# A change to a kernel

A Trainium2 kernel in raw Bass. Each change is traced through the code before it is run; then its result is given, and at the end why.

## The inputs

From the reference program:

~~~python
D_MODEL = 1024
BATCH = 1
SEQ = 256
DEPTH = 2
GRID_W = 64
Q_BLOCK = 128
EPS = 1e-6
MIN_FORGET = 1e-20
A_HEADS = 6
A_KV_HEADS = 2
A_GROUP = A_HEADS // A_KV_HEADS
A_HEAD_DIM = 64
A_AXIS_DIM = A_HEAD_DIM // 2
ROPE_THETA = 10000.0
A_WIDTH = A_HEADS * A_HEAD_DIM
A_KV_WIDTH = A_KV_HEADS * A_HEAD_DIM
B_HEADS = 4
B_HEAD_DIM = 48
B_V_DIM = 2 * B_HEAD_DIM
B_QK_WIDTH = B_HEADS * 2 * B_HEAD_DIM
B_WIDTH = B_HEADS * B_V_DIM
C_HEADS = 4
C_KEY_DIM = 64
C_VAL_DIM = 64
C_KEY_WIDTH = C_HEADS * C_KEY_DIM
C_VAL_WIDTH = C_HEADS * C_VAL_DIM
C_CHUNK = 16
D_MIX = A_WIDTH + B_WIDTH + C_VAL_WIDTH
IN_SPLITS = (A_WIDTH, A_KV_WIDTH, A_KV_WIDTH,
             B_QK_WIDTH, B_QK_WIDTH, B_WIDTH,
             C_KEY_WIDTH, C_KEY_WIDTH, C_KEY_WIDTH, C_VAL_WIDTH, C_VAL_WIDTH)
IN_COLS = A_WIDTH + 2 * A_KV_WIDTH + 2 * B_QK_WIDTH + B_WIDTH + 3 * C_KEY_WIDTH + 2 * C_VAL_WIDTH
D_FF = 2816
CONV_W = 3
MIX_WIDTH = D_MODEL
GROUP_WIDTH = MIX_WIDTH // 4
MIX_HEAD_DIM = 64
def setup_inputs(seed=0):
    out = dict(first_inputs(seed))
    for name, value in second_inputs(seed + 1).items():
        if name != "x":
            out[name + "_2"] = value
    return out
def setup_inputs(seed=0):
    import zlib
    import numpy as np
    out = dict(_drawn_inputs(seed))
    spreads = {}
    factors = {'a_q_norm': 8.0,
     'a_k_norm': 8.0,
     'b_q_norm': 3.301,
     'b_k_norm': 3.329,
     'b_sub_norm': 3.078,
     'c_out_norm': 4.299,
     'conv_b': 2.855,
     'mla_q_norm_2': 8.0,
     'mla_kv_norm_2': 7.128,
     'cf_dw_b_2': 4.908,
     'cf_ln_g_2': 7.369,
     'cf_ln_b_2': 7.287,
     'swa_sinks_2': 8.0,
     'mix_norm_g_2': 5.044}
    for name, (base, spread) in spreads.items():
        noise = np.random.default_rng([zlib.crc32(name.encode()), seed]).standard_normal(out[name].shape)
        drawn = base * np.exp(spread * noise) if base else spread * noise
        out[name] = __import__('jax').numpy.asarray(drawn.astype(out[name].dtype))
    for name, factor in factors.items():
        out[name] = (out[name] * factor).astype(out[name].dtype)
    return out
~~~

## The kernel

This version passes the check below. Parts that the changes do not touch are left out, as marked.

~~~python
import math
from contextlib import ExitStack
import numpy as np
import concourse.bass as bass
from concourse import mybir
from concourse.alu_op_type import AluOpType as ALU
F32 = mybir.dt.float32
F32R = mybir.dt.float32r
I32 = mybir.dt.int32
U32 = mybir.dt.uint32
ACT = mybir.ActivationFunctionType
AX = mybir.AxisListType
P = 128
SEQ = 256
TT = SEQ // P
D = 1024
DC = D // P
# ... lines 18 to 23 left out
A_HEADS, A_KV, A_DIM = 6, 2, 64
B_HEADS, B_DIM = 4, 48
B_V = 2 * B_DIM
C_HEADS, C_DIM = 4, 64
# ... lines 28 to 37 left out
M_QK = M_NOPE + M_ROPE
CF_K = 31
S_HEADS, S_KV, S_DIM, WINDOW = 4, 2, 64, 128
PH, NK, TOPK = 8, 128, 16
LEVELS = [1, 2, 4, 8, 16, 32, 64]
SLOTS = 4
class Chain:
    def __init__(self, sem):
        self.sem, self.n = sem, 0
# ... lines 47 to 50 left out
class Kernel:
    def __init__(self, nc, ctx, ins, out):
        self.nc, self.ctx, self.ins, self.out = nc, ctx, ins, out
        self.sems = {}
        self.x = self.sb("x", [P, TT, D], F32)
        self.hT_hi = self.sb("hT_hi", [P, DC, SEQ], F32R)
        self.hT_lo = self.sb("hT_lo", [P, DC, SEQ], F32R)
        self.raw = self.sb("w_raw", [P, SLOTS, D], F32)
        self.w_hi = self.sb("w_hi", [P, SLOTS, 512], F32R)
        self.w_lo = self.sb("w_lo", [P, SLOTS, 512], F32R)
        self.ident = self.sb("ident", [P, P], F32)
        self.iota = self.sb("iota", [P, NK], F32)
        self.sem_names = ([f"raw{i}_in" for i in range(SLOTS)] + ["w_hi_done", "w_lo_done", "w_used"])
        for n in self.sem_names:
            self.sem(n)
        self.restart()
    def sb(self, name, shape, dt, ctx=None):
        return (ctx or self.ctx).enter_context(self.nc.sbuf_tensor(name, shape, dt))
    def ps(self, name, shape, ctx):
        return ctx.enter_context(self.nc.psum_tensor(name, shape, F32))
    def sem(self, name):
        if name not in self.sems:
            self.sems[name] = self.ctx.enter_context(self.nc.semaphore(name))
        return self.sems[name]
    def restart(self):
        self.half = 0
        self.ahead = 0
# ... lines 78 to 89 left out
        for q, (src, width) in enumerate(pieces):
            self.load_piece(sp, self.half // 2 + q, src, width)
    def load_piece(self, sp, p, src, width=512, rep=0):
        if p >= SLOTS:
            sp.wait_ge(self.sem("w_lo_done"), 2 * (p - SLOTS + 1) + 2 * SLOTS * rep)
        dst = self.raw[:, p % SLOTS, 0:2 * width]
        sp.dma_start(dst, src).then_inc(self.sem(f"raw{p % SLOTS}_in"), 16)
# ... lines 97 to 110 left out
    def row_half(self, pe, k, c, banks, width=512, rep=0):
        pe.wait_ge(self.sem("w_lo_done"), k + 1 + 2 * SLOTS * rep)
        hi, lo = self.w_hi[:, k % SLOTS, 0:width], self.w_lo[:, k % SLOTS, 0:width]
        for t in range(TT):
            cols = slice(t * P, (t + 1) * P)
            self.nc.tensor.matmul(banks[t], self.hT_hi[:, c, cols], hi, start=(c == 0), stop=False)
            self.nc.tensor.matmul(banks[t], self.hT_hi[:, c, cols], lo, start=False, stop=False)
            last = self.nc.tensor.matmul(banks[t], self.hT_lo[:, c, cols], hi, start=False, stop=(c == DC - 1))
        last.then_inc(self.sem("w_used"), 1)
    def col_half(self, pe, k, bank, rep=0):
        pe.wait_ge(self.sem("w_lo_done"), k + 1 + 2 * SLOTS * rep)
        for j in range(4):
# ... lines 123 to 127 left out
            last = self.nc.tensor.matmul(bank, lo, self.hT_hi[:, c, :], start=False, stop=(c == DC - 1))
        last.then_inc(self.sem("w_used"), 1)
    def out_half(self, pe, k, act_hi, act_lo, acc, h, start, stop, rep=0):
        pe.wait_ge(self.sem("w_lo_done"), k + 1 + 2 * SLOTS * rep)
        hi, lo = self.w_hi[:, k % SLOTS, :], self.w_lo[:, k % SLOTS, :]
        for t in range(TT):
            cols = slice(t * P, (t + 1) * P)
# ... lines 135 to 137 left out
            last = self.nc.tensor.matmul(bank, act_lo[:, cols], hi, start=False, stop=stop)
        last.then_inc(self.sem("w_used"), 1)
# ... lines 140 to 143 left out
def bcast_mid(ap, n):
    v = ap.unsqueeze(len(ap.shape) - 1)
    return v.to_broadcast([*ap.shape[:-1], n, ap.shape[-1]])
def bcast_last(ap, n):
    return ap.unsqueeze(len(ap.shape)).to_broadcast([*ap.shape, n])
def rms_rows(K, src, dst, ctx, name, sync=None):
# ... lines 150 to 170 left out
def transpose_split(K, src, gain, ctx, name, sync=None):
    nc = K.nc
    ps = K.ps(f"{name}_ps", [P, DC, 512], ctx)
    turned, hi_done = K.sem(f"{name}_turned"), K.sem(f"{name}_hi_done")
    with nc.Block() as block:
# ... lines 176 to 185 left out
        def _(act):
            for c in range(DC):
                act.wait_ge(turned, c + 1)
                g = 1.0 if gain is None else gain[:, c:c + 1]
                nc.scalar.activation(K.hT_hi[:, c, :], ps[:, c, 0:SEQ], ACT.Copy,
                                     scale=g).then_inc(hi_done, 1)
# ... lines 192 to 202 left out
def project(K, ctx, name, blocks, rows_dst, tiles, cols_dst, after=(), also=None):
# ... lines 204 to 275 left out
    K.ahead = len(after)
def gated_loop(K, ctx, name, n_tiles, n_up, unroll, up_src, down_src, gate_dve, act_in, mult_by, acc):
# ... lines 278 to 285 left out
    up = K.ps(f"{name}_up", [P, 2, n_up, 512], ctx)
# ... lines 287 to 291 left out
    pre_done, gelu_done, act_done, hi_done, lo_done = (
        K.sem(f"{name}_{s}_done") for s in ("pre", "gelu", "act", "hi", "lo"))
# ... lines 294 to 303 left out
    with nc.Block() as block:
# ... lines 305 to 317 left out
        def _(act):
            def gelu(j, n):
# ... lines 320 to 324 left out
                nc.scalar.activation(ge[:, b, :], act_in(up, b), ACT.Gelu).then_inc(gelu_done, 1)
# ... lines 326 to 343 left out
        def _(dve):
# ... lines 345 to 348 left out
            def multiply(j, n):
                b = j % 2
                dve.wait_ge(gelu_done, j + 1 + unroll * n)
                nc.vector.tensor_tensor(ac[:, b, :], ge[:, b, :], mult_by(up, b, j + unroll * n),
                                        ALU.mult).then_inc(act_done, 1)
# ... lines 354 to 393 left out
    K.ahead = 0
def attention(K, ctx, name, groups, probs):
# ... lines 396 to 408 left out
    with nc.Block() as block:
# ... lines 410 to 445 left out
        def _(act):
            for g, gr in enumerate(groups):
# ... lines 448 to 450 left out
                src, scale = (s_ps, gr["scale"]) if gr["bias"] is None else (s_sb, 1.0)
# ... lines 452 to 465 left out
                    nc.vector.tensor_scalar(low[:, g, :], top[:, g, :], -gr["scale"], None,
                                            ALU.mult).then_inc(max_done, 1)
# ... lines 468 to 472 left out
                        ins = nc.vector.scalar_tensor_tensor(s_sb[:, g % 3, u, :], s_ps[:, g % 3, u, :], gr["scale"],
                                                             gr["bias"], ALU.mult, ALU.add)
                else:
                    ins = nc.vector.scalar_tensor_tensor(s_sb[:, g % 3], s_ps[:, g % 3], gr["scale"],
                                                         gr["bias"], ALU.mult, ALU.add)
# ... lines 478 to 508 left out
def turn_heads(K, ctx, name, sources, dst):
    nc = K.nc
    ps = K.ps(f"{name}_ps", [P, 4, 2, SEQ], ctx)
# ... lines 512 to 515 left out
    with nc.Block() as block:
# ... lines 517 to 533 left out
        def _(dve):
            for g in range(1, groups, 2):
                dve.wait_ge(turned, g + 1)
                m = min(2, n - 2 * g)
                nc.vector.tensor_copy(dst[0:d, 2 * g:2 * g + m, :], ps[0:d, g % 4, 0:m]).then_inc(out_odd, 1)
# ... lines 539 to 592 left out
def mixer_a(K, rows, gains, cos_sin, mix):
    nc = K.nc
    nh = A_HEADS + A_KV
    with ExitStack() as ctx:
# ... lines 597 to 615 left out
        for t in range(TT):
            for h in range(0, A_HEADS, 2):
                hs = (h, h + 1)
                groups.append(dict(
                    t=t, q=[T[:, i, t * P:(t + 1) * P] for i in hs],
                    k=[T[:, A_HEADS + i // (A_HEADS // A_KV), :] for i in hs],
                    scale=A_DIM ** -0.5, bias=None, sink=None, mix=None,
# ... lines 623 to 633 left out
def mixer_b(K, rows, c0, gains, g0, lam_rows, lconst, alibi, mix):
# ... lines 635 to 637 left out
    with ExitStack() as ctx:
# ... lines 639 to 665 left out
        with ExitStack() as c2:
# ... lines 667 to 670 left out
            for t in range(TT):
                for h in range(B_HEADS):
                    groups.append(dict(
                        t=t, q=[T[:, 2 * h + u, t * P:(t + 1) * P] for u in range(2)],
                        k=[T[:, 2 * B_HEADS + 2 * h + u, :] for u in range(2)],
                        scale=B_DIM ** -0.5, bias=alibi[:, t, h, :], sink=None, mix=nlam,
# ... lines 677 to 684 left out
def mixer_c(K, cols, rows, c0, gains, logits, lb_weights, masks, mix):
    nc = K.nc
    HT = C_HEADS * C_DIM // P
    with ExitStack() as ctx:
        sb = lambda n, s, d=F32: K.sb(n, s, d, ctx)
# ... lines 690 to 705 left out
        S = {n: K.sem(f"c_{n}") for n in ("lb1", "lb2", "sig", "f", "ln", "exp", "X", "upd", "prod", "copied", "out", "diag")}
# ... lines 707 to 709 left out
        with nc.Block() as block:
            @block.vector
            def _(dve):
                K.dve.link(dve, nc.vector.tensor_reduce(mx[:, 0:HT], lg, AX.X, ALU.max))
                nc.vector.tensor_tensor(v3(pr), lg, bcast_last(mx[:, 0:HT], L), ALU.subtract).then_inc(S["lb1"], 1)
# ... lines 715 to 735 left out
            def _(act):
                act.wait_ge(S["lb1"], 1)
                nc.scalar.activation(m2, pr, ACT.Exp).then_inc(S["lb2"], 1)
                nc.scalar.activation(E[:, 0].rearrange("p a h s -> p (a h s)"),
                                     cols[:, HT:3 * HT, :].rearrange("p a s -> p (a s)"), ACT.Sigmoid).then_inc(S["sig"], 1)
# ... lines 741 to 832 left out
        with ExitStack() as c2:
            o = K.ps("c_out", [P, TT, 512], c2)
            with nc.Block() as block:
                @block.tensor
                def _(pe):
                    for t in range(TT):
                        for h in range(C_HEADS):
                            v = lambda c: rows[:, c, c0 + h * C_DIM:c0 + (h + 1) * C_DIM]
                            dst = o[:, t, h * C_DIM:(h + 1) * C_DIM]
# ... lines 842 to 848 left out
        dst = mix[:, :, D - C_HEADS * C_DIM:D]
# ... lines 850 to 854 left out
def first_layer(K, l):
    nc, I = K.nc, K.ins
    with ExitStack() as ctx:
        cols = K.sb("p1_cols", [P, 104 + 4], F32, ctx)
        lconst = K.sb("p1_consts", [P, 4], F32, ctx)
        loads, cols_in = K.sem("small_in"), K.sem("cols_in")
        with ExitStack() as c1:
            gains = K.sb("p1_rows", [P, I["rows1"].shape[1]], F32, c1)
            rows = K.sb("row_products", [P, TT, ROW1_W], F32, c1)
            chans = K.sb("col_products", [P, COL1[1] // P, SEQ], F32, c1)
            cos_sin = K.sb("axial_cos_sin", [P, 2, TT, 256], F32, c1)
            alibi = K.sb("alibi", [P, TT, B_HEADS, SEQ], F32, c1)
            masks = K.sb("scan_masks", [P, 1 + len(LEVELS), P], U32, c1)
            mix = K.sb("mixed", [P, TT, D], F32, c1)
            blocks, c = [], 0
            for b, (_, w) in enumerate(ROW1):
                blocks.append((layer_row(I[f"w_in_r{b}"], l), w, c))
                c += w
            tiles = layer_row(I["w_in_c"], l)
# ... lines 874 to 877 left out
            def small(sp):
                sp.dma_start(cols[:], layer_row(I["cols1"], l)).then_inc(cols_in, 16)
                K.prefetch(sp, first_pieces(blocks, tiles))
                for dst, src in ((gains[:], layer_vec(I["rows1"], l).partition_broadcast(P)),
                                 (lconst[:], layer_vec(I["lconst"], l).partition_broadcast(P)),
                                 (cos_sin[:], I["cos_sin"]), (alibi[:], I["alibi"]), (masks[:], I["masks"])):
                    sp.dma_start(dst, src).then_inc(loads, 16)
                sp.wait_ge(cols_in, 16)
            with ExitStack() as c2:
                rms_rows(K, K.x, mix, c2, "norm1", small)
                K.ahead = SLOTS
                transpose_split(K, mix, cols[:, 0:DC], c2, "turn1")
            with ExitStack() as c2:
                project(K, c2, "in1", blocks, rows, tiles, chans, first_pieces(out_blocks, None), (loads, 5 * 16))
# ... lines 892 to 898 left out
            mixer_c(K, chans, rows, 1792, gains[:, gc:gl], cols[:, 104:108], lconst[:, 2:4], masks, mix)
# ... lines 900 to 907 left out
        with ExitStack() as c1:
            h = K.sb("ffn_in", [P, TT, D], F32, c1)
            with ExitStack() as c2:
                rms_rows(K, K.x, h, c2, "norm2")
                transpose_split(K, h, cols[:, DC:2 * DC], c2, "turn3")
        with ExitStack() as c1:
            acc = K.ps("ffn_acc", [P, TT, 2, 512], c1)
            cv = K.sb("ffn_conv", [P, 2, SEQ], F32, c1)
            taps = cols[:, 16:104].rearrange("p (i q) -> p i q", q=4)
            tap_done = [K.sem(f"ffn_tap{q}_done") for q in range(2)]
            def conv(dve, up, b, i, done):
                g = up[:, b, 0, 0:SEQ]
# ... lines 920 to 928 left out
            gated_loop(K, c1, "ffn", FT, 2, 4,
                       up_src, down_src,
                       conv, lambda up, b: cv[:, b, :], lambda up, b, i: up[:, b, 1, 0:SEQ], acc)
# ... lines 932 to 941 left out
def rotary_table(K, positions, inv_freq, table):
# ... lines 943 to 949 left out
    with ExitStack() as ctx:
# ... lines 951 to 955 left out
        with nc.Block() as block:
# ... lines 957 to 961 left out
            def _(dve):
                link = lambda ins: K.dve.link(dve, ins)
                V = nc.vector
                dve.wait_ge(loads, 32)
                link(V.tensor_copy(pos[:], pos_i[:]))
                for t in range(TT):
                    ins = V.tensor_scalar(ang[:, 1, t, :], inv[:], pos[:, t:t + 1], None, ALU.mult)
                link(ins)
                link(V.tensor_scalar(k[:, 0], ang[:, 1], 1.0 / (2 * math.pi), MAGIC, ALU.mult, ALU.add))
                link(V.tensor_scalar(k[:, 1], k[:, 0], MAGIC, None, ALU.subtract))
                link(V.scalar_tensor_tensor(r[:, 0], k[:, 1], -C1, ang[:, 1], ALU.mult, ALU.add))
                link(V.scalar_tensor_tensor(ang[:, 0], k[:, 1], -C2, r[:, 0], ALU.mult, ALU.add))
                link(V.scalar_tensor_tensor(r[:, 1], k[:, 1], -C3, ang[:, 0], ALU.mult, ALU.add))
                link(V.tensor_scalar(r[:, 0], r[:, 1], math.pi / 2, None, ALU.add))
                link(V.tensor_scalar(k[:, 0], r[:, 0], math.pi, -2 * math.pi, ALU.is_gt, ALU.mult))
                link(V.tensor_tensor(r[:, 0], r[:, 0], k[:, 0], ALU.add))
                V.tensor_scalar(r[:], r[:], EDGE, -EDGE, ALU.min, ALU.max).then_inc(ready, 1)
                dve.wait_ge(ready, 2)
                for c in range(2):
                    for h in range(M_HEADS):
                        V.tensor_copy(table[:, c].rearrange("p (t h) w -> p t h w", t=TT)[:, :, h, :], sc[:, c])
# ... lines 983 to 986 left out
def layer_norm(K, name, src, dst, gain, bias, width):
# ... lines 988 to 990 left out
    with ExitStack() as ctx:
# ... lines 992 to 995 left out
        with nc.Block() as block:
            @block.vector
            def _(dve):
# ... lines 999 to 1008 left out
                for t in range(TT):
                    ins = nc.vector.tensor_scalar(dst[:, t], src[:, t], mv[:, t, 0:1], rt[:, t:t + 1],
                                                  ALU.subtract, ALU.mult)
                K.dve.link(dve, ins)
                for t in range(TT):
                    ins = nc.vector.tensor_tensor(dst[:, t], dst[:, t], gain, ALU.mult)
                K.dve.link(dve, ins)
                for t in range(TT):
                    nc.vector.tensor_tensor(dst[:, t], dst[:, t], bias, ALU.add)
# ... lines 1018 to 1021 left out
def convolutions(K, chans, cols, mix, cf_gain, cf_bias):
    nc = K.nc
    sig, turned, done = K.sem("cf_sigmoid"), K.sem("conv_turned"), K.sem("conv_done")
    with ExitStack() as ctx:
# ... lines 1026 to 1029 left out
        with ExitStack() as c2:
            ps = K.ps("conv_ps", [P, TT, 4, P], c2)
            with nc.Block() as block:
# ... lines 1033 to 1036 left out
                def _(dve):
# ... lines 1038 to 1040 left out
                    tap = lambda c, j: (cols[:, 3 * c + j:3 * c + j + 1] if c < 2 else
                                        cols[:, 6 + CF_K * (c - 2) + j:7 + CF_K * (c - 2) + j])
                    width = lambda c: 3 if c < 2 else CF_K
                    for c in range(4):
                        b = 0.0 if c < 2 else cols[:, 6 + 2 * CF_K + c - 2:7 + 2 * CF_K + c - 2]
# ... lines 1046 to 1070 left out
def mixer_attention(K, rows, gains, table, mix, mb, wb, w_uq, w_ukv):
    nc = K.nc
    SW = M_QR + M_KVR + M_ROPE
    with ExitStack() as ctx:
# ... lines 1075 to 1077 left out
        with ExitStack() as c2:
# ... lines 1079 to 1094 left out
            with ExitStack() as c3:
                ps = K.ps("m_up", [P, 2, TT, 512], c3)
                with nc.Block() as block:
                    @block.tensor
                    def _(pe):
                        for t in range(TT):
                            cs = slice(t * P, (t + 1) * P)
# ... lines 1102 to 1121 left out
            with nc.Block() as block:
# ... lines 1123 to 1127 left out
                def _(dve):
                    for t in range(TT):
                        hs = slice(t * M_HEADS, (t + 1) * M_HEADS)
                        nc.vector.tensor_copy(k2[:, hs, 0:M_NOPE],
                                              kv[:, t, 0:M_HEADS * M_NOPE].rearrange("p (h e) -> p h e", h=M_HEADS))
                        nc.vector.tensor_copy(k2[:, hs, M_NOPE:M_QK],
                                              bcast_mid(kpe[:, t].rearrange("p s w -> p (s w)"), M_HEADS))
# ... lines 1135 to 1142 left out
        for t in range(TT):
            cs = slice(t * P, (t + 1) * P)
            for h in range(0, M_HEADS, 2):
                v = lambda i: (lambda c: kv[:, c, 256 + i * M_V:256 + (i + 1) * M_V])
                groups.append(dict(t=t, q=[TM[:, i, cs] for i in (h, h + 1)], k=[TM[:, M_HEADS + i, :] for i in (h, h + 1)],
                                   scale=M_QK ** -0.5, bias=mb[:, t, :], sink=None, mix=None,
                                   v=[v(i) for i in (h, h + 1)], out=[o[:, t, i * M_V:(i + 1) * M_V] for i in (h, h + 1)]))
            for j in range(S_KV):
# ... lines 1151 to 1153 left out
                groups.append(dict(t=t, q=[TS[:, i, cs] for i in hs], k=[TS[:, S_HEADS + j, :]] * 2,
                                   scale=S_DIM ** -0.5, bias=wb[:, t, 2 * j:2 * j + 2, :], sink=sinks[:, 2 * j:2 * j + 2],
                                   mix=None, v=[vs, vs], out=[o[:, t, 256 + i * S_DIM:256 + (i + 1) * S_DIM] for i in hs]))
        attention(K, ctx, "m_att", groups, sums)
        with nc.Block() as block:
            @block.vector
            def _(dve):
                for t in range(TT):
                    for half, c0 in enumerate((256, 768)):
                        r = sums[:, 4 * t + 2 * half:4 * t + 2 * half + 2, :].rearrange("p a b -> p (a b)")
                        nc.vector.tensor_tensor(mix[:, t, c0:c0 + 256].rearrange("p (h w) -> p h w", h=4),
                                                o[:, t, 256 * half:256 * half + 256].rearrange("p (h w) -> p h w", h=4),
                                                bcast_last(r, 64), ALU.mult)
HALF = NK // 2
BODY = 4
def passes(eng, body, peel_last=False):
    body(0)
    with eng.Fori(1, HALF // BODY - peel_last) as n:
        body(n)
    if peel_last:
        body(HALF // BODY - 1)
def is_first(n):
    return isinstance(n, int) and n == 0
def tile_of(buf, i, part=slice(None)):
    if isinstance(i, int):
# ... lines 1179 to 1187 stand in the diff
        self.ahead = K.ahead
    def take_banks(self, ctx):
        self.up = self.K.ps(f"{self.name}_up", [P, 2, 512], ctx)
    def sync(self, sp):
        K, k0 = self.K, self.k0
        def body(n):
            for j in range(self.ahead if is_first(n) else 0, BODY):
                K.load_piece(sp, k0 // 2 + j, self.src(BODY * n + j), rep=n)
        passes(sp, body)
        for q, (src, width) in enumerate(self.next):
            K.load_piece(sp, k0 // 2 + HALF + q, src, width)
    def scalar(self, act):
        K, k0 = self.K, self.k0
# ... lines 1201 to 1208 stand in the diff
                    K.split_hi(act, k0 + 2 * j + h, rep=n)
                if j > 0 or not is_first(n):
                    gelu(j - 1, n)
        passes(act, body)
        gelu(BODY - 1, rounds - 1)
    def tensor_tile(self, pe, j, n):
        if j >= 2 or not is_first(n):
            pe.wait_ge(self.gelu_done, j - 1 + BODY * n)
        for h in range(2):
# ... lines 1218 to 1223 stand in the diff
class DownPhase:
    def __init__(self, K, ctx, name, act_buf, src, next_pieces, acc, bufs, start, stop):
        self.K, self.act_buf, self.src, self.next, self.acc = K, act_buf, src, next_pieces, acc
        self.hi, self.lo = bufs
        self.k0, self.start, self.stop = K.half, start, stop
        self.hi_done, self.lo_done = K.sem(f"{name}_hi_done"), K.sem(f"{name}_lo_done")
        self.ahead = K.ahead
    sync = UpPhase.sync
    split_lo = UpPhase.split_lo
    end = UpPhase.end
    def scalar(self, act):
        K, k0 = self.K, self.k0
        def body(n):
            for j in range(BODY):
                if j >= 2 or not is_first(n):
                    act.wait_ge(K.sem("w_used"), k0 + 2 * j - 2 + 2 * SLOTS * n)
                K.nc.scalar.activation(self.hi[:, j % 2, :], tile_of(self.act_buf, j + BODY * n),
                                       ACT.Copy).then_inc(self.hi_done, 1)
                for h in range(2):
                    K.split_hi(act, k0 + 2 * j + h, rep=n)
        passes(act, body)
    def act_lo(self, dve, j, n):
        dve.wait_ge(self.hi_done, j + 1 + BODY * n)
        self.K.nc.vector.tensor_tensor(self.lo[:, j % 2, :], tile_of(self.act_buf, j + BODY * n),
                                       self.hi[:, j % 2, :].bitcast(F32), ALU.subtract).then_inc(self.lo_done, 1)
    def tensor_tile(self, pe, j, n):
        pe.wait_ge(self.lo_done, j + 1 + BODY * n)
        last = isinstance(n, int) and n == HALF // BODY - 1 and j == BODY - 1
        for h in range(2):
            self.K.out_half(pe, self.k0 + 2 * j + h, self.hi[:, j % 2, :], self.lo[:, j % 2, :], self.acc, h,
# ... lines 1254 to 1314 stand in the diff
    with K.nc.Block() as block:
        @block.sync
        def _(sp):
            phase.sync(sp)
        @block.scalar
        def _(act):
            phase.scalar(act)
# ... lines 1322 to 1328 stand in the diff
                for j in range(BODY):
                    if down:
                        phase.act_lo(dve, j, n)
# ... lines 1332 to 1341 stand in the diff
                for j in range(BODY):
                    if gates:
                        gates.tensor(pe, j, n)
# ... lines 1345 to 1351 stand in the diff
    HP = 2 * PH
    NEG_MAX = -3.0e38
    HK = PH * TOPK
    V = nc.vector
    with ExitStack() as ctx:
        sb = lambda n, s, d=F32: K.sb(n, s, d, ctx)
        sc = sb("key_scores", [P, TT, HP, NK])
        top = sb("top_scores", [P, TT, HP, TOPK])
        topi = sb("top_index", [P, TT, HP, TOPK], U32)
        topf = sb("top_index_f", [P, TT, HP, TOPK])
        best = sb("best_scores", [P, TT, PH, TOPK])
        bj = sb("best_index", [P, TT, PH, TOPK], U32)
        part = sb("best_part", [P, TT, 2, HK], U32)
        partf = sb("best_part_f", [P, TT, 2, HK])
        res = sb("chosen_rows", [P, TT, 3, HK])
        sm = sb("gate_sums", [P, TT, PH])
        loads, exp_done = K.sem("keys_in"), K.sem("gate_exp")
        scored, copied = K.sem("keys_scored"), K.sem("keys_copied")
        with ExitStack() as c2:
            keys = K.sb("sub_keys", [P, HP, NK], F32, c2)
            ps = K.ps("key_scores_ps", [P, TT, HP // 4, 4, NK], c2)
# ... lines 1373 to 1391 left out
        K.half_filled = 0
        def fill(dve):
            if K.half_filled < 2 * HALF:
                K.split_lo(dve, phase.k0 + K.half_filled)
# ... lines 1396 to 1401 left out
        with ExitStack() as c2:
            phase.take_banks(c2)
            rest = K.sb("scores_rest", [P, 2, NK], F32, c2)
# ... lines 1405 to 1407 left out
            with nc.Block() as block:
                @block.sync
                def _(sp):
                    phase.sync(sp)
                @block.tensor
                def _(pe):
                    passes(pe, lambda n: [phase.tensor_tile(pe, j, n) for j in range(BODY)])
                def top16(dve, jobs):
                    for src, spare, v, i in jobs:
                        ins = V.max(v[:, 0:8], src)
                    link(dve, ins)
                    for src, spare, v, i in jobs:
                        V.max_index(i[:, 0:8], v[:, 0:8], src)
                        ins = V.match_replace(spare, v[:, 0:8], src, NEG_MAX)
                    link(dve, ins)
                    for src, spare, v, i in jobs:
                        ins = V.max(v[:, 8:16], spare)
                    link(dve, ins)
                    for src, spare, v, i in jobs:
                        ins = V.max_index(i[:, 8:16], v[:, 8:16], spare)
                    return ins
                @block.vector
                def _(dve):
# ... lines 1431 to 1434 left out
                    K.dve.link(dve, V.tensor_copy(topf[:], topi[:]))
                    for t in range(TT):
                        tv = top[:, t].rearrange("p (h a) k -> p h a k", a=2)
                        for h in range(0, PH, 2):
                            for u in range(2):
                                ins = V.tensor_tensor(cand[:, u].rearrange("p (a b) -> p a b", a=TOPK),
                                                      bcast_last(tv[:, h + u, 0, :], TOPK),
                                                      bcast_mid(tv[:, h + u, 1, :], TOPK), ALU.add)
# ... lines 1443 to 1445 left out
                    for t in range(TT):
                        ins = V.tensor_tensor(res[:, t, 2, :].rearrange("p (h k) -> p h k", h=PH), best[:, t],
                                              bcast_last(best[:, t, :, 0], TOPK), ALU.subtract)
                    ins.then_inc(exp_done, 1)
                    for t in range(TT):
                        flat = bj[:, t].rearrange("p h k -> p (h k)")
                        V.tensor_scalar(part[:, t, 0, :], flat, 4, None, ALU.logical_shift_right)
                        ins = V.tensor_scalar(part[:, t, 1, :], flat, 15, None, ALU.bitwise_and)
                    link(dve, ins)
                    link(dve, V.tensor_copy(partf[:], part[:]))
                    for t in range(TT):
                        tf = topf[:, t].rearrange("p (h a) k -> p h a k", a=2)
                        for a in range(2):
                            link(dve, V.tensor_tensor(eq[:], bcast_last(partf[:, t, a, :], TOPK),
                                                      bcast_mid(iota16, HK), ALU.is_equal))
                            for h in range(PH):
                                e = eq[:, h * TOPK:(h + 1) * TOPK, :]
                                ins = V.tensor_tensor(e, e, bcast_mid(tf[:, h, a, :], TOPK), ALU.mult)
# ... lines 1464 to 1466 left out
                            link(dve, V.tensor_reduce(res[:, t, a, :], eq[:], AX.X, ALU.add))
                    while K.half_filled < 2 * HALF:
# ... lines 1469 to 1471 left out
                    for t in range(TT):
                        ins = V.tensor_reduce(sm[:, t, :], g4(t), AX.X, ALU.add)
                    link(dve, ins)
                    link(dve, V.reciprocal(sm[:], sm[:]))
                    for t in range(TT):
                        V.tensor_tensor(g4(t), g4(t), bcast_last(sm[:, t, :], TOPK), ALU.mult)
                @block.scalar
                def _(act):
                    phase.scalar(act)
                    act.wait_ge(exp_done, 1)
                    nc.scalar.activation(res[:, :, 2, :], res[:, :, 2, :], ACT.Exp).then_inc(exp_done, 1)
            phase.end()
        with ExitStack() as c2:
            turn_heads(K, c2, "chosen", [(lambda t, j=j: res[:, t, j, :]) for j in range(3)], chosen)
def second_layer(K, l, table):
    nc, I = K.nc, K.ins
# ... lines 1488 to 1493 left out
    u_src = lambda i0: (lambda i: piece(I["peer_u_c"], l, NK, i + i0))
    v_src = lambda i0: (lambda i: piece(I["peer_v"], l, NK, i + i0))
    ahead = lambda src: [(src(i), 512) for i in range(SLOTS)]
    with ExitStack() as c1:
        gains = K.sb("p2_rows", [P, I["rows2"].shape[1]], F32, c1)
        cols = K.sb("p2_cols", [P, I["cols2"].shape[2]], F32, c1)
        rows = K.sb("row_products2", [P, TT, ROW2_W], F32, c1)
        mix = K.sb("mixed2", [P, TT, D], F32, c1)
        mixn = K.sb("mixed2_normed", [P, TT, D], F32, c1)
        causal = K.sb("causal", [P, TT, SEQ], F32, c1)
        window = K.sb("window", [P, TT, S_HEADS, SEQ], F32, c1)
        w_uq = K.sb("m_w_uq", [P, 2, M_HEADS * M_QK], F32, c1)
        w_ukv = K.sb("m_w_ukv", [P, 512], F32, c1)
        with ExitStack() as c2:
            chans = K.sb("col_products2", [P, 10, SEQ], F32, c2)
            with ExitStack() as c3:
                def small(sp):
                    K.prefetch(sp, first_pieces(in_blocks, in_tiles))
                    for dst, src in ((cols[:], layer_row(I["cols2"], l)),
# ... lines 1513 to 1515 left out
                        sp.dma_start(dst, src).then_inc(loads, 16)
                transpose_split(K, K.x, None, c3, "turn4", small)
            K.ahead = SLOTS
# ... lines 1519 to 1521 left out
            convolutions(K, chans, cols, mix, gains[:, GA:GA + 256], gains[:, GA + 256:GA + 512])
# ... lines 1523 to 1528 left out
            project(K, c2, "out2", out_blocks, mix, None, None, first_pieces([], q_tiles))
        with nc.Block() as block:
            @block.vector
            def _(dve):
                nc.vector.scalar_tensor_tensor(mixn[:], K.x[:], ALPHA, mix[:], ALU.mult, ALU.add)
        g1 = GA + 512 + D
        layer_norm(K, "ln1", mixn, K.x, gains[:, g1:g1 + D], gains[:, g1 + D:g1 + 2 * D], D)
    with ExitStack() as c1:
        chosen = K.sb("chosen", [P, 3, SEQ], F32, c1)
        act = [K.sb("expert_act0", [P, HALF, SEQ], F32, c1)]
        with ExitStack() as c2:
            transpose_split(K, K.x, None, c2, "turn6")
        with ExitStack() as c2:
            qT = K.sb("peer_qT", [P, 2 * PH, SEQ], F32, c2)
            with ExitStack() as c3:
                project(K, c3, "peer_q", [], None, q_tiles, qT, ahead(u_src(0)))
# ... lines 1545 to 1561 stand in the diff
                @block.vector
                def _(dve):
                    xv = K.x[:].rearrange("p t (h n) -> p t h n", h=2)
                    for t in range(TT):
                        nc.vector.scalar_tensor_tensor(xv[:, t], xv[:, t], ALPHA, acc[:, t], ALU.mult, ALU.add)
    with ExitStack() as c2:
        ln2 = K.sb("ln2_rows", [P, 2 * D], F32, c2)
        with nc.Block() as block:
            @block.sync
            def _(sp):
                sp.dma_start(ln2[:], layer_vec(I["ln2_rows"], l).partition_broadcast(P)).then_inc(late, 16)
                sp.wait_ge(late, 16)
        layer_norm(K, "ln2", K.x, K.x, ln2[:, 0:D], ln2[:, D:2 * D], D)
    K.clear()
def constants():
    f = np.float32
# ... lines 1578 to 1599 left out
    return {
        "causal": by_token(causal)[:, :, 0],
        "window": by_token(window),
        "iota": np.broadcast_to(np.arange(NK, dtype=f), (P, NK)),
# ... lines 1604 to 1618 left out
def layouts(a):
# ... lines 1620 to 1628 left out
    for b, (c0, w) in enumerate(ROW1):
# ... lines 1630 to 1641 left out
    for i, (c0, w) in enumerate(ROW2):
# ... lines 1643 to 1648 left out
    out["sub_keys"] = b["peer_sub_keys"].reshape(L, 2 * PH, NK, P).transpose(0, 3, 1, 2)
    out["peer_u_c"] = b["peer_u"].reshape(L, NK, NK, DC, P).transpose(0, 1, 4, 3, 2).reshape(L * NK, P, D)
    out["peer_v"] = b["peer_v"].reshape(L * NK, P, D)
    out["positions"] = b["positions"].reshape(TT, P).T
    return out
def build(nc, ins, out, layers=(True, True)):
    with ExitStack() as ctx:
        K = Kernel(nc, ctx, ins, out)
        first = K.sem("first_in")
        with nc.Block() as block:
            @block.sync
            def _(sp):
                sp.dma_start(K.x[:], ins["x"].rearrange("b (t p) d -> p (b t) d", p=P)).then_inc(first, 16)
                sp.dma_start(K.ident[:], ins["ident"]).then_inc(first, 16)
                sp.dma_start(K.iota[:], ins["iota"]).then_inc(first, 16)
# ... lines 1664 to 1686 left out
    arrays, ins = {}, {}
    for name, a in laid.items():
        arrays[f"in_{name}"] = np.ascontiguousarray(a)
        ins[name] = nc.dram_tensor(f"in_{name}", a.shape, mybir.dt.from_np(a.dtype), kind="ExternalInput").ap()
# ... lines 1691 to 1694 left out
~~~

## The check

Each version is built for the chip and then run in the instruction-level simulator with its race detector on. The run must end, and the outputs must be finite and agree with the reference within bounds. A version can fail by a data race, a semaphore race, a deadlock, NaN or inf, wrong values, a read of memory that it has not written, or a refusal by the build. The simulator fills memory that was never written with NaN and refuses most reads of bytes that still belong to an earlier tile.

## Change 1, to the kernel above

~~~diff
--- before.py
+++ after.py
@@ -1179,9 +1179,10 @@
         return buf[:, i, part]
     return buf[:, bass.ds(i, 1), part].rearrange("p a s -> p (a s)")
 class UpPhase:
-    def __init__(self, K, ctx, name, act_buf, src, next_pieces):
-        self.K, self.act_buf, self.src, self.next = K, act_buf, src, next_pieces
+    def __init__(self, K, ctx, name, act_buf, src, next_pieces, spare=None):
+        self.K, self.act_buf, self.src, self.next, self.spare = K, act_buf, src, next_pieces, spare
         self.k0, self.name = K.half, name
+        self.scaled = K.sem(f"{name}_scaled")
         if ctx is not None:
             self.take_banks(ctx)
         self.gelu_done = K.sem(f"{name}_gelu_done")
@@ -1201,8 +1202,13 @@
         rounds = HALF // BODY
         def gelu(j, n):
             act.wait_ge(K.sem("w_used"), k0 + 2 * j + 2 + 2 * SLOTS * n)
-            K.nc.scalar.activation(tile_of(self.act_buf, j + BODY * n), self.up[:, j % 2, 0:SEQ],
-                                   ACT.Gelu).then_inc(self.gelu_done, 1)
+            if self.spare is None:
+                dst = tile_of(self.act_buf, j + BODY * n)
+            else:
+                dst = self.spare[:, j % 2, :]
+                if j >= 2 or not is_first(n):
+                    act.wait_ge(self.scaled, j - 1 + BODY * n)
+            K.nc.scalar.activation(dst, self.up[:, j % 2, 0:SEQ], ACT.Gelu).then_inc(self.gelu_done, 1)
         def body(n):
             for j in range(BODY):
                 for h in range(2):
@@ -1218,6 +1224,12 @@
             self.K.col_half(pe, self.k0 + 2 * j + h, self.up[:, j % 2, 0:SEQ], rep=n)
     def split_lo(self, dve, j, h, n):
         self.K.split_lo(dve, self.k0 + 2 * j + h, rep=n)
+    def scale(self, dve, j, n, moved):
+        dve.wait_ge(self.gelu_done, j + 1 + BODY * n)
+        if moved is not None:
+            dve.wait_ge(*moved)
+        a = tile_of(self.act_buf, j + BODY * n)
+        self.K.nc.vector.tensor_tensor(a, a, self.spare[:, j % 2, :], ALU.mult).then_inc(self.scaled, 1)
     def end(self):
         self.K.half += 2 * HALF
         self.K.ahead = len(self.next)
@@ -1254,61 +1266,82 @@
                             start=(self.start and is_first(n) and j == 0), stop=self.stop and last, rep=n)
 class GatePhase:
     TOK = 8
-    def __init__(self, K, name, act_buf, i0, iota, chosen, bufs, ps):
-        self.K, self.act_buf, self.i0, self.iota, self.chosen = K, act_buf, i0, iota, chosen
+    def __init__(self, K, name, acts, iota, chosen, bufs, ps):
+        self.K, self.acts, self.iota, self.chosen = K, acts, iota, chosen
         self.one, self.wgt, self.ps = *bufs, ps
-        self.eq_done, self.weighed, self.made, self.multiplied, self.moved = (
-            K.sem(f"{name}_{s}") for s in ("eq_done", "weighed", "made", "multiplied", "moved"))
+        self.eq_done, self.weighed, self.made, self.multiplied, self.moved, self.ones = (
+            K.sem(f"{name}_{s}") for s in ("eq_done", "weighed", "made", "multiplied", "moved", "ones"))
     def picks(self, j, b, n):
         t = self.TOK
         if isinstance(n, int):
             return self.chosen[:, j, 2 * t * n + t * b:2 * t * n + t * (b + 1)]
         return self.chosen[:, j, bass.ds(n * (2 * t) + t * b, t)]
+    def fill_ones(self, pool, tiles):
+        self.K.nc.gpsimd.memset(self.acts[1][:, tiles, :], 1.0).then_inc(self.ones, 1)
     def first_keys(self, dve, b, n):
         V = self.K.nc.vector
-        V.tensor_tensor(self.wgt[:, b], bcast_last(self.picks(0, b, n), HALF),
-                        bcast_mid(self.iota[:, self.i0:self.i0 + HALF], self.TOK), ALU.is_equal).then_inc(self.eq_done, 1)
+        V.tensor_tensor(self.wgt[:, b], bcast_last(self.picks(0, b, n), NK),
+                        bcast_mid(self.iota, self.TOK), ALU.is_equal).then_inc(self.eq_done, 1)
     def weigh(self, pool, b, n):
         pool.wait_ge(self.eq_done, b + 1 + 2 * n)
-        self.K.nc.gpsimd.tensor_tensor(self.wgt[:, b], self.wgt[:, b], bcast_last(self.picks(2, b, n), HALF),
+        self.K.nc.gpsimd.tensor_tensor(self.wgt[:, b], self.wgt[:, b], bcast_last(self.picks(2, b, n), NK),
                                        ALU.mult).then_inc(self.weighed, 1)
     def second_keys(self, dve, b, n):
         V = self.K.nc.vector
         V.tensor_tensor(self.one[:, b], bcast_last(self.picks(1, b, n), NK),
                         bcast_mid(self.iota, self.TOK), ALU.is_equal).then_inc(self.made, 1)
-    def tensor_bank(self, pe, b, n):
+    def group(self, pe, b, n):
         pe.wait_ge(self.made, b + 1 + 2 * n)
         pe.wait_ge(self.weighed, b + 1 + 2 * n)
-        if b or not is_first(n):
-            pe.wait_ge(self.moved, 2 * n - 1 + 2 * b)
+        if not is_first(n):
+            pe.wait_ge(self.moved, 2 * n - 1 + b)
         for u in range(self.TOK):
             ins = self.K.nc.tensor.matmul(self.ps[:, b, u, :], self.one[:, b, u, :], self.wgt[:, b, u, :],
                                           start=True, stop=True)
         ins.then_inc(self.multiplied, 1)
-    def multiply(self, dve, b, n):
+    def multiply(self, dve, b, n, scaled):
         dve.wait_ge(self.multiplied, b + 1 + 2 * n)
         t = self.TOK
         cols = (slice(2 * t * n + t * b, 2 * t * n + t * (b + 1)) if isinstance(n, int) else bass.ds(n * (2 * t) + t * b, t))
-        a = self.act_buf[:, :, cols].rearrange("p i t -> p t i")
-        self.K.nc.vector.tensor_tensor(a, a, self.ps[:, b], ALU.mult).then_inc(self.moved, 1)
-    def vector(self, dve, j, n, after):
+        for half, buf in enumerate(self.acts):
+            if half:
+                dve.wait_ge(*scaled)
+            a = buf[:, :, cols].rearrange("p i t -> p t i")
+            ins = self.K.nc.vector.tensor_tensor(a, a, self.ps[:, b, :, half * HALF:(half + 1) * HALF], ALU.mult)
+        ins.then_inc(self.moved, 1)
+    def vector(self, dve, phase, j, n, after):
+        if after == 1 and (j > 0 or not is_first(n)):
+            if is_first(n) and j == 1:
+                dve.wait_ge(self.ones, 1)
+            moved = None if is_first(n) else (self.moved, 2 * n - (j < 2))
+            phase.scale(dve, *((j - 1, n) if j else (BODY - 1, n - 1)), moved)
         if (j, after) == (0, 0):
             self.first_keys(dve, 0, n)
-        elif (j, after) == (0, 1):
+        elif (j, after) == (1, 0):
             self.second_keys(dve, 0, n)
         elif (j, after) == (1, 1) and not is_first(n):
-            self.multiply(dve, 1, n - 1)
+            self.multiply(dve, 1, n - 1, (phase.scaled, BODY * n + 1))
         elif (j, after) == (2, 0):
             self.first_keys(dve, 1, n)
-        elif (j, after) == (2, 1):
+        elif (j, after) == (3, 0):
             self.second_keys(dve, 1, n)
         elif (j, after) == (3, 1):
-            self.multiply(dve, 0, n)
+            if is_first(n):
+                dve.wait_ge(self.ones, 2)
+            self.multiply(dve, 0, n, (phase.scaled, BODY * n + BODY - 1))
     def tensor(self, pe, j, n):
         if j == 1 and not is_first(n):
-            self.tensor_bank(pe, 1, n - 1)
+            self.group(pe, 1, n - 1)
         elif j == 3:
-            self.tensor_bank(pe, 0, n)
+            self.group(pe, 0, n)
+    def gpsimd(self, pool):
+        def body(n):
+            self.weigh(pool, 0, n)
+            if is_first(n):
+                self.fill_ones(pool, slice(BODY, HALF))
+            self.weigh(pool, 1, n)
+        self.fill_ones(pool, slice(0, BODY))
+        passes(pool, body)
 def peer_phase(K, phase, gates):
     last = HALF // BODY - 1
     down = isinstance(phase, DownPhase)
@@ -1322,7 +1355,7 @@
         if gates:
             @block.gpsimd
             def _(pool):
-                passes(pool, lambda n: [gates.weigh(pool, b, n) for b in range(2)])
+                gates.gpsimd(pool)
         @block.vector
         def _(dve):
             def body(n):
@@ -1332,10 +1365,11 @@
                     for h in range(2):
                         phase.split_lo(dve, j, h, n)
                         if gates:
-                            gates.vector(dve, j, n, h)
+                            gates.vector(dve, phase, j, n, h)
             passes(dve, body)
             if gates:
-                gates.multiply(dve, 1, last)
+                phase.scale(dve, BODY - 1, last, (gates.moved, 2 * last + 1))
+                gates.multiply(dve, 1, last, (phase.scaled, HALF))
         @block.tensor
         def _(pe):
             def body(n):
@@ -1345,7 +1379,7 @@
                     phase.tensor_tile(pe, j, n)
             passes(pe, body, peel_last=down and phase.stop)
             if gates:
-                gates.tensor_bank(pe, 1, last)
+                gates.group(pe, 1, last)
     phase.end()
 def choose_experts(K, l, qT, iota16, chosen, phase):
     nc, I = K.nc, K.ins
@@ -1545,17 +1579,18 @@
             up = UpPhase(K, None, "up0", act[0], u_src(0), ahead(u_src(HALF)))
             choose_experts(K, l, qT, K.iota[:, 0:TOPK], chosen, up)
         act.append(K.sb("expert_act1", [P, HALF, SEQ], F32, c1))
-        one = K.sb("onehot_second", [P, 2, GatePhase.TOK, NK], F32, c1)
-        wgt = K.sb("onehot_first_gated", [P, 2, GatePhase.TOK, HALF], F32, c1)
-        gps = K.ps("gates_ps", [P, 2, GatePhase.TOK, HALF], c1)
         with ExitStack() as c2:
-            up = UpPhase(K, c2, "up1", act[1], u_src(HALF), ahead(v_src(0)))
-            peer_phase(K, up, GatePhase(K, "gate0", act[0], 0, K.iota[:], chosen, (one, wgt), gps))
+            one = K.sb("onehot_second", [P, 2, GatePhase.TOK, NK], F32, c2)
+            wgt = K.sb("onehot_first_gated", [P, 2, GatePhase.TOK, NK], F32, c2)
+            gelu = K.sb("expert_gelu", [P, 2, SEQ], F32, c2)
+            gps = K.ps("gates_ps", [P, 2, GatePhase.TOK, NK], c2)
+            up = UpPhase(K, c2, "up1", act[1], u_src(HALF), ahead(v_src(0)), gelu)
+            peer_phase(K, up, GatePhase(K, "gates", act, K.iota[:], chosen, (one, wgt), gps))
         with ExitStack() as c2:
             acc = K.ps("peer_acc", [P, TT, 2, 512], c2)
             bufs = [K.sb(f"expert_{x}", [P, 2, SEQ], F32R, c2) for x in ("hi", "lo")]
             down = DownPhase(K, c2, "down0", act[0], v_src(0), ahead(v_src(HALF)), acc, bufs, True, False)
-            peer_phase(K, down, GatePhase(K, "gate1", act[1], HALF, K.iota[:], chosen, (one, wgt), gps))
+            peer_phase(K, down, None)
             down = DownPhase(K, c2, "down1", act[1], v_src(HALF), [], acc, bufs, False, True)
             peer_phase(K, down, None)
             with nc.Block() as block:
~~~

### Trace

1. The diff, in order.
 - `UpPhase.__init__` gains `spare` and semaphore `{name}_scaled`.
 - `gelu` writes `spare[:, j % 2]` when a spare exists, after a wait on `scaled`.
 - New `scale`: act tile *= spare, increments `scaled`.
 - `GatePhase` holds both act buffers and adds semaphore `ones`; `wgt` and `ps` grow from HALF to NK. `fill_ones` is a Pool memset of `acts[1]`.
 - `group` replaces `tensor_bank`, with `moved` thresholds changed from `2n-1+2b` to `2n-1+b`.
 - `multiply` now gates both halves. `vector` is rescheduled, and `gpsimd` interleaves the fills.
 - `peer_phase` calls these and adds a tail `scale`.
 - `second_layer` runs one gate phase beside up1 and none beside down0; buffers move into `c2`.

2. PSUM. `gates_ps` is 2\*8\*128\*4 = 8192 bytes, 4 banks; `up` is [2,512] fp32, 2 banks. That makes 6 of 8. Each b owns two whole banks. One matmul writes 128 columns (512 bytes), inside one bank. Down phases need 4 banks for `peer_acc`, with `gates_ps` already released. The `multiply` read `ps[:, b, :, half*64:...]` crosses two banks; the Trainium skill (Advanced Engine Details) states that trn2 can read several PSUM banks in one instruction. It is one PSUM input beside one SBUF input, which is legal.

3. SBUF, in bytes.
 - Persistent: x 8192, hT 16384, raw 16384, w_hi and w_lo 16384, ident 512, iota 512 = 58368.
 - `chosen` 3072, act0 65536, act1 65536: total 192512.
 - The old peak, in the down phases: one 8192 + wgt 4096 + hi/lo 4096 = 208896.
 - New, in up1: one 8192 + wgt 8192 + gelu 2048 = 210944. New down phases: 196608.
 - The limit by the SBUF page is 224 KiB less 16 KiB, about 212,800, leaving about 1,900 for the rotary `table`.
 
 `table` is [P, 2, TT\*M_HEADS, w]. M_HEADS is 4, since o's 256 columns split into four heads. That gives 64w bytes: w = 16 costs 1024, w = 32 costs exactly 2048. `M_ROPE` and the allocation are left out. Whether it fits cannot be closed fully from printed lines; nothing printed exceeds the limit.

4. DVE first trip, n = 0.
 - j0: `first_keys(0)`. j1: `second_keys(0)`, wait `ones >= 1`, `scale` tile 0. j2: `first_keys(1)`, scale tile 1.
 - j3: `second_keys(1)`, scale tile 2, wait `ones >= 2`, `multiply(0,0)` with `(scaled, 3)`.
 
 Three scales have been issued, so 3 is reachable. `moved` becomes 1. Does scale read unwritten act1? Tiles 0..3 come from `fill_ones(slice(0, BODY))`, counted by `ones` 1. The multiply over tiles 0..63 waits for 2, the fill of 4..63. Pool issues memset, `weigh(0,0)`, memset, `weigh(1,0)`; both wait only on `eq_done`, so it reaches both fills.

5. DVE trip n = 1.
 - j0: `scale(3, 0)`, gelu_done >= 4, moved >= 1; scaled 4.
 - j1: scale tile 4, moved >= 1, scaled 5; `multiply(1,0)` waits `(scaled, 5)` and multiplied >= 2; moved 2.
 - j2 and j3: scale tiles 5 and 6 with moved >= 2; scaled 7; `multiply(0,1)` waits 4+3 = 7; moved 3.
 
 At n = 7: j0 waits moved >= 13, the value after n = 6's `multiply(0,6)`. The `multiply(1,6)` waits scaled 29: 28 tiles through tile 27, plus tile 28. In the last trip moved ends at 31; the tail scale waits 2\*15+1 = 31, and the final multiply waits scaled 64 and multiplied 32. Every overlapping read-modify-write of act1 is therefore separated by a semaphore, which DVE needs even against itself.

6. Spare slots on ACT. `gelu(j-1, n)` at j = 0 has j = -1: slot -1 % 2 = 1, tile 4n-1, which is odd, so `scale(3, n-1)` reads the same slot. The wait `scaled >= j-1+4n` for tile i is i-1, meaning tile i-2 is scaled. That is the prior tenant of the slot. The trailing `gelu(3, 15)` waits 62, also right.

7. Does the new ACT–DVE loop deadlock? `scale(i-1)` follows split_lo of tile i and waits gelu i-1. Gelu i-1 needs PE tile i-1 and scale i-3, both issued earlier in the chain. PE tile 4n+2 precedes `group(0,n)`, which precedes tile 4n+3. Of PE's work, DVE's `multiply(0,n)` needs nothing past that group, and the scale before it nothing past PE tile 4n+2. At j1, scale tile 4n needs PE tile 4n, ahead of `group(1,n-1)`. The internals of `split_hi` are left out; its w_used wait concerns earlier slots in any consistent reading. No cycle appears.

8. `group` thresholds. `group(0,n)` waits 2n-1, which is `multiply(0,n-1)`, the last reader of bank pair 0. `group(1,n-1)` gets an expression, so `is_first` is False and it waits 2(n-1)-1+1 = 2n-2, which is `multiply(1,n-2)`. At n = 1 this is a wait for 0, immediately true, and bank pair 1 has no earlier reader. The last one, `group(1,15)`, waits 30. Could PE write pair 1 while DVE reads pair 0? Yes, but the banks are disjoint.

9. Reuse of `wgt` and `one`. `first_keys(0,n)` follows `multiply(0,n-1)`, which waited multiplied >= 2n-1, so PE is done with slot 0. `first_keys(1,n)` at j2 follows `multiply(1,n-1)`, multiplied >= 2n. The `second_keys` calls come later still. Pool's weigh of the same slot precedes that matmul through `weighed`.

10. Values. The matmul gives [second key, first key] per token, 128 by 128; columns 0..63 gate act0 and 64..127 gate act1, matching `u_src(0)` and `u_src(HALF)`. Sixteen rounds of 16 tokens cover 256. act1 = 1 \* gelu \* gate in either order, so the product is the same to rounding. act0 was finished in the earlier block.

11. Names and operands. Constructor arguments line up. `2 * n - (j < 2)` subtracts a bool, an int in Python. The gate semaphores drop from ten to six, plus two `scaled`. Pool's memset and product touch only SBUF. `if gates` guards all uses when None is passed. In up0 `spare` is None, so its old path and act0 writes stay.

12. Weighing. No race, cycle or wrong index was found. The riskiest new access is the full-tile multiply of act1 amid row-wise scales; `dve.wait_ge(*scaled)` and the `moved` wait in `scale` close it. The residual risk is SBUF space, about 1,900 bytes before the unseen table. A pass is the forecast.

Verdict before the run: it passes the check (chance of passing: 85 in 100).

### Result

The version passed the check.

## Why change 1 passed

A near version failed with a data race:

~~~text
RaceCondition: Single-core race (core 0)
READ(expert_act1) without proper synchronization with prior op WRITE(expert_act1) which is DVE instruction #1961, but this READ is only synchronized with DVE instructions through #1960.
Prior Instruction I-8575 : DVE TensorTensor wait:S[up1_gelu_done]>=2 out=[dt.float32@expert_act1_set+256:[[16384, 128], [1, 256]]] in=[dt.float32@expert_act1_set+256:[[16384, 128], [1, 256]], dt.float32@expert_gelu_set+256:[[512, 128], [1, 256]]] op=AluOpType.mult  update:S[up1_scaled]++1
[cut]
~~~

From that version to this one:

~~~diff
--- before.py
+++ after.py
@@ -1225,6 +1225,8 @@
     def split_lo(self, dve, j, h, n):
         self.K.split_lo(dve, self.k0 + 2 * j + h, rep=n)
-    def scale(self, dve, j, n):
+    def scale(self, dve, j, n, moved):
         dve.wait_ge(self.gelu_done, j + 1 + BODY * n)
+        if moved is not None:
+            dve.wait_ge(*moved)
         a = tile_of(self.act_buf, j + BODY * n)
         self.K.nc.vector.tensor_tensor(a, a, self.spare[:, j % 2, :], ALU.mult).then_inc(self.scaled, 1)
@@ -1298,9 +1300,11 @@
                                           start=True, stop=True)
         ins.then_inc(self.multiplied, 1)
-    def multiply(self, dve, b, n):
+    def multiply(self, dve, b, n, scaled):
         dve.wait_ge(self.multiplied, b + 1 + 2 * n)
         t = self.TOK
         cols = (slice(2 * t * n + t * b, 2 * t * n + t * (b + 1)) if isinstance(n, int) else bass.ds(n * (2 * t) + t * b, t))
         for half, buf in enumerate(self.acts):
+            if half:
+                dve.wait_ge(*scaled)
             a = buf[:, :, cols].rearrange("p i t -> p t i")
             ins = self.K.nc.vector.tensor_tensor(a, a, self.ps[:, b, :, half * HALF:(half + 1) * HALF], ALU.mult)
@@ -1310,5 +1314,6 @@
             if is_first(n) and j == 1:
                 dve.wait_ge(self.ones, 1)
-            phase.scale(dve, *((j - 1, n) if j else (BODY - 1, n - 1)))
+            moved = None if is_first(n) else (self.moved, 2 * n - (j < 2))
+            phase.scale(dve, *((j - 1, n) if j else (BODY - 1, n - 1)), moved)
         if (j, after) == (0, 0):
             self.first_keys(dve, 0, n)
@@ -1316,5 +1321,5 @@
             self.second_keys(dve, 0, n)
         elif (j, after) == (1, 1) and not is_first(n):
-            self.multiply(dve, 1, n - 1)
+            self.multiply(dve, 1, n - 1, (phase.scaled, BODY * n + 1))
         elif (j, after) == (2, 0):
             self.first_keys(dve, 1, n)
@@ -1324,5 +1329,5 @@
             if is_first(n):
                 dve.wait_ge(self.ones, 2)
-            self.multiply(dve, 0, n)
+            self.multiply(dve, 0, n, (phase.scaled, BODY * n + BODY - 1))
     def tensor(self, pe, j, n):
         if j == 1 and not is_first(n):
@@ -1364,6 +1369,6 @@
             passes(dve, body)
             if gates:
-                phase.scale(dve, BODY - 1, last)
-                gates.multiply(dve, 1, last)
+                phase.scale(dve, BODY - 1, last, (gates.moved, 2 * last + 1))
+                gates.multiply(dve, 1, last, (phase.scaled, HALF))
         @block.tensor
         def _(pe):
~~~

The easiest place to break is `acts[1]`, which the Vector engine updates in place in two shapes. `scale` rewrites one 256-column tile, while `multiply` reads all 64 tiles for 8 tokens.

Program order on that queue does not make the write visible. The Trainium skill (VectorE: DVE Perf Modes) states that the DRAIN does not make a same-engine read-after-write safe, and the message applies the same rule.

In the near version `multiply(dve, 0, n)` waited on `multiplied`, and at the first trip on `ones`, but never on `scaled`. The message's writer waits `up1_gelu_done` >= 2 and writes at +256, so it is `scale` of tile 1. The reader is cut; it is likely `multiply(0, 0)`. PE issued its tile 2 before that group, so `multiplied` covers the `split_lo` issued just before this scale. That fits "through #1960".

Here `dve.wait_ge(*scaled)` stands before the second half, with `BODY * n + BODY - 1` = 3 at n = 0: tiles 0 to 2 are done. `BODY * n + 1` serves slot 1, and `HALF` = 64 the tail.

The reverse order, a scale after a full-height multiply, is held by `dve.wait_ge(*moved)`: 1 and then 2 at n = 1, and 31 at the tail. What its absence alone would do is not run.

The trace in hindsight. The forecast was right. Step 5 decided it: scaled 5 and 7 at n = 1, moved >= 13 at n = 7, and 31, 64 and 32 at the tail all recount correctly. Step 4 gives the 3 for the first multiply. 

Step 3 left the rotary `table` open against about 1,900 spare bytes, since its allocation is left out; the pass settles that the build found room. Step 7 rested on the left-out internals of `split_hi`; the run ended, so no deadlock arose in the simulator. Neither result settles timing on a chip.

To carry over. When two Vector instructions update one buffer in place along different axes, check a semaphore wait in both directions, and count its value at the first trip, a loop trip and the tail.
